# A change to a kernel

A Trainium2 kernel in Tile. Each change is traced through the code before it is run; then its result is given, and at the end why.

## The inputs

From the reference program:

~~~python
D_MODEL = 1024
BATCH = 1
SEQ = 256
DEPTH = 2
GRID_W = 64
CTX_LEN = 256
D_FF = ((8 * D_MODEL // 3 + 255) // 256) * 256
HALF_STEP = 0.5
N_MOD = 9
RMS_EPS = 1e-6
NEG_INF = -1e30
CONV_CH = D_MODEL // 4
CONV_K = 3
POOL_CH = D_MODEL // 4
POOL_WINDOWS = (2, 4, 8, 16)
POOL_GROUP = POOL_CH // 4
NA_HEAD_DIM = 64
NA_CH = D_MODEL // 2
NA_HEADS = NA_CH // NA_HEAD_DIM
NA_KH_MAX = 8
NA_KW = 16
NA_QC = 16
NA_KB = NA_QC + NA_KW - 1
D_MIX = CONV_CH + POOL_CH + NA_CH
OFF_B = CONV_CH
OFF_C = 2 * CONV_CH
OFF_P = 3 * CONV_CH
OFF_Q = 3 * CONV_CH + POOL_CH
OFF_K = OFF_Q + NA_CH
OFF_V = OFF_K + NA_CH
D_IN = OFF_V + NA_CH
DEPTH_2 = 1
D_MIX_2 = D_MODEL
RET_HEADS = 4
RET_DK = 128
RET_DV = 128
RET_CHUNK = 128
NSA_HEADS = 8
NSA_KV_GROUPS = 2
NSA_HPG = NSA_HEADS // NSA_KV_GROUPS
NSA_DH = 64
CMP_LEN = 32
CMP_STRIDE = 16
CMP_HID = 256
SEL_BLOCK = 64
SEL_TOPN = 16
WINDOW = 512
Q_BLOCK = 128
FORCED_SCORE = 1e9
ROPE_THETA = 10000.0
PEER_HEADS = 8
PEER_NKEYS = 128
def setup_inputs(seed=0):
    out = dict(first_inputs(seed))
    for name, value in second_inputs(seed + 1).items():
        if name != "x":
            out[name + "_2"] = value
    return out
def setup_inputs(seed=0):
    import zlib
    import numpy as np
    out = dict(_drawn_inputs(seed))
    spreads = {}
    factors = {'b_mod': 3.187,
     'norm_g': 4.059,
     'rpb': 8.0,
     'b_ada_2': 3.094,
     'g_norm_mix_2': 7.786,
     'pe_cmp_k_2': 8.0,
     'pe_cmp_v_2': 7.004,
     'w_cmp_k1_2': 3.443,
     'b_cmp_k1_2': 8.0,
     'w_cmp_k2_2': 3.182,
     'b_cmp_v1_2': 41.377,
     'g_norm_ffn_2': 6.626,
     'g_norm_final_2': 7.736}
    for name, (base, spread) in spreads.items():
        noise = np.random.default_rng([zlib.crc32(name.encode()), seed]).standard_normal(out[name].shape)
        drawn = base * np.exp(spread * noise) if base else spread * noise
        out[name] = __import__('jax').numpy.asarray(drawn.astype(out[name].dtype))
    for name, factor in factors.items():
        out[name] = (out[name] * factor).astype(out[name].dtype)
    return out
~~~

## The kernel

This version passes the check below. Parts that the changes do not touch are left out, as marked.

~~~python
from contextlib import ExitStack
import numpy as np
import concourse.bass as bass
import concourse.tile as tile
from concourse import mybir
F32 = mybir.dt.float32
F32R = mybir.dt.float32r
BF16 = mybir.dt.bfloat16
U32 = mybir.dt.uint32
AF = mybir.ActivationFunctionType
OP = mybir.AluOpType
AX = mybir.AxisListType
P = 128
S = 256
D = 1024
KD = D // P
# ... lines 17 to 26 left out
def shape_constants():
# ... lines 28 to 33 left out
    st = np.clip(qc - 8, 0, 48)
# ... lines 35 to 39 left out
    for g, w in enumerate((2, 4, 8, 16)):
# ... lines 41 to 84 left out
def lay_out(i):
# ... lines 86 to 94 left out
    def cols(v):
# ... lines 96 to 98 left out
    a["xin"] = ca(xx.reshape(2, S, KD, P).transpose(3, 0, 2, 1).reshape(P, 2 * KD * S))
    a["cv"] = np.stack([np.asarray(i["c"])[0], np.asarray(i["c_ctx"]), np.asarray(i["c_2"])[0]])
    a["cvt"] = ca(np.stack([np.asarray(i["c"])[0], np.asarray(i["c_ctx"])]).reshape(2, KD, P).transpose(2, 1, 0).reshape(P, 2 * KD))
    a["wmod0"] = ca(np.asarray(i["w_mod"])[0][:, :2 * D].reshape(KD, P, 2 * D))
    a["wmod"] = ca(np.asarray(i["w_mod"]).transpose(0, 2, 1).reshape(2, 72, P, D))
    a["wada"] = ca(np.asarray(i["w_ada_2"])[0].T.reshape(48, P, D))
    a["bmod"] = cols(i["b_mod"])
    a["bada"] = cols(np.asarray(i["b_ada_2"])[0])
    a["gn"] = np.concatenate([cols(i["norm_g"]), cols(i["final_g"]), cols(np.asarray(i["g_norm_mix_2"])[0]),
                              cols(np.asarray(i["g_norm_ffn_2"])[0])], 1)
    w1 = fm(np.asarray(i["ffn_w_in"]).reshape(4, D, 2 * DFF)).reshape(4, 2, NF, P, D)
    a["w1"] = ca(w1.transpose(0, 2, 1, 3, 4).reshape(4, 2 * NF, P, D))
    a["w2"] = fm(np.asarray(i["ffn_w_out"]).reshape(4, DFF, D))
# ... lines 112 to 123 left out
    a["pools"] = cols(i["pool_scale"])
# ... lines 125 to 132 left out
    a["win2t"] = ca(np.concatenate([vs, vw, gt], 1).reshape(KD, P, 280).transpose(1, 0, 2).reshape(P, KD * 280))
# ... lines 134 to 140 left out
    a["bc1"] = cols(np.stack([np.asarray(i["b_cmp_k1_2"])[0], np.asarray(i["b_cmp_v1_2"])[0]]))
# ... lines 142 to 145 left out
    a["wdn"] = ca(np.asarray(i["peer_down_2"])[0].reshape(P, P, KD, P).transpose(1, 3, 2, 0).reshape(P, P, D))
    a["wup"] = np.asarray(i["peer_up_2"])[0].reshape(P, P, D)
    a["gfin"] = np.asarray(i["g_norm_final_2"])[0] if np.asarray(i["g_norm_final_2"]).ndim > 1 else np.asarray(i["g_norm_final_2"])
    a["gfin"] = a["gfin"].reshape(1, D)
    a["con1"] = np.concatenate(list(CON1.values()), 1)
    a["conb"] = np.concatenate(list(CONB.values()), 1)
    a["con2"] = np.concatenate(list(CON2.values()), 1)
    return a
RG_YIELD = (1,)
MIX2_ORDER = [(s[0], int(s[1])) for s in "r0 q0 q1 c0 q2 c1 c2 q3 c3 c4 r1 c5 c6 c7 r2 r3".split()]
# ... lines 156 to 162 left out
class Stream:
    def __init__(self, nc, ahead, split_ahead):
        self.nc, self.units, self.pos, self.loaded, self.done = nc, [], 0, 0, 0
# ... lines 166 to 168 left out
        self.last = {}
        self.busy = 0
        self.held = False
    def add(self, label, ap, split=True):
        self.units.append((label, ap, ap.shape[-1], split))
    def ring(self, start, raw, hl):
        self.rings.append((start, raw, hl))
    def index(self, *label):
        return [u[0] for u in self.units].index(label)
    def free(self, which, u):
        return u < 0 or (u < self.done if which == 1 and self.units[u][3] else u < self.busy)
    def buf(self, i, which):
        r = [x for x in self.rings if x[0] <= i][-1][which]
        j = min(range(len(r)), key=lambda j: self.last.get((which, r[j][0]), -1))
        key = (which, r[j][0])
        if not self.free(which, self.last.get(key, -1)):
            return None
        self.last[key] = i
        return r[j][1]
    def load(self, upto):
        while self.loaded < min(upto, len(self.units)):
            i = self.loaded
            _, ap, n, _ = self.units[i]
            raw = self.buf(i, 1)
            if raw is None:
                return
            self.nc.sync.dma_start(raw[:, :n], ap)
            self.raws[i] = raw
            self.loaded += 1
    def split(self, upto):
        nc = self.nc
        while self.done < min(upto, len(self.units)):
            i = self.done
            self.load(i + 1)
            label, _, n, split = self.units[i]
            if i not in self.raws:
                return
            if split:
                hl = self.buf(i, 2)
                if hl is None:
                    return
                if hl.shape[-1] == SPLIT:
                    o = 8 if wide(label) else 0
                    hl = hl[:, o:o + 2048].rearrange("p (a n) -> p a n", a=2)
                raw = self.raws.pop(i)
                nc.scalar.activation(hl[:, 0, :n], raw[:, :n], AF.Copy)
                if i in (1, 2) or label[0] == "wdn" or (label[0] == "win2f" and label[1] > 7 or label[0] == "win2r" or label[:2] == ("winf", 1) and label[2] in (0, 4, 11) or label[0] == "wout2" and label[1] < 5):
                    nc.gpsimd.tensor_tensor(hl[:, 1, :n], raw[:, :n], hl[:, 0, :n].bitcast(F32), OP.subtract)
                else:
                    nc.vector.tensor_tensor(hl[:, 1, :n], raw[:, :n], hl[:, 0, :n].bitcast(F32), OP.subtract)
                self.hls[i] = hl
            self.done += 1
    def take(self, labels):
        self.busy = self.pos
        us = [self.next(*l, hold=True) for l in labels]
        return us
    def next(self, *label, hold=False):
        i = self.pos
        if not hold:
            self.busy = i
        assert self.units[i][0] == label, (self.units[i][0], label)
        self.pos += 1
        self.split(i + 1)
        assert self.done > i, (label, self.last, self.busy)
        if not self.held:
            self.split(i + 1 + self.split_ahead)
        self.load(i + 1 + self.ahead)
        if not self.units[i][3]:
            return self.raws.pop(i)
        return self.hls.pop(i)
def build(tc, I, out, dbg=None):
    with ExitStack() as ctx:
        Build(ctx, tc, I, out, dbg or {}).run()
class Build:
    def __init__(self, ctx, tc, I, out, dbg):
        self.ctx, self.tc, self.nc, self.I, self.out, self.dbg = ctx, tc, tc.nc, I, out, dbg
    def dump(self, name, ap):
        if name in self.dbg:
            self.nc.sync.dma_start(self.dbg[name], ap)
    def mm3(self, o, wh, wl, xh, xl, start, stop):
        mm = self.nc.tensor.matmul
# ... lines 250 to 266 stand in the diff
        return b
    def split2(self, dst, src):
        nc = self.nc
        nc.scalar.activation(dst[0], src, AF.Copy)
        nc.vector.tensor_tensor(dst[1], src, dst[0].bitcast(F32), OP.subtract)
    def run(self):
        nc, tc, ctx, I = self.nc, self.tc, self.ctx, self.I
        ctx.enter_context(tc.manual_schedule())
        base = ctx.enter_context(tc.tile_pool(name="base", bufs=1))
        psum = ctx.enter_context(tc.tile_pool(name="psum", bufs=1, space=bass.MemoryType.PSUM))
        self.bank = [psum.tile([P, 512], F32, name=f"bank{b}") for b in range(8)]
        self.X = base.tile([P, 2, KD, S], F32, name="X")
        self.Hh = base.tile([P, 2, KD, S], F32R, name="Hh")
        self.Hl = base.tile([P, 2, KD, S], F32R, name="Hl")
        raw = [base.tile([P, 1024], F32, name=f"raw{j}") for j in range(2)]
        base.tile([P, 56], F32, name="gap0")
        hl = [base.tile([P, SPLIT], F32R, name=f"hl{j}") for j in range(2)]
        self.con1 = base.tile([P, N1], F32, name="con1")
        self.mad2 = base.tile([P, 48], F32, name="mad2")
        self.half = base.tile([P, 4], F32, name="halfc")
        base.tile([P, 16], F32, name="gap1")
        self.sm = ctx.enter_context(tc.tile_pool(name="small", bufs=2))
        self.W = Stream(nc, 5, 3)
        self.plan()
        fb = ExitStack()
        fbp = fb.enter_context(tc.tile_pool(name="fb", bufs=1))
        self.G = fbp.tile([P, 2, 8, 512], F32R, name="G")
        self.Gh, self.Gl = self.G[:, 0], self.G[:, 1]
        self.raws = [("r0", raw[0]), ("r1", raw[1]), ("r2", fbp.tile([P, 1024], F32, name="raw2"))]
        fbp.tile([P, 56], F32, name="gap2")
        self.hls = [("h0", hl[0]), ("h1", hl[1])]
        self.hls += [(f"h{j}", fbp.tile([P, SPLIT], F32R, name=f"hl{j}")) for j in (2, 3)]
        W = self.W
        W.ring(0, self.raws, self.hls)
        cc = self.np_cc = base.tile([P, KD, 2], F32, name="cc")
        nc.sync.dma_start(cc.rearrange("p k c -> p (k c)"), I["cvt"])
        nc.sync.dma_start(self.con1, I["con1"])
        nc.vector.memset(self.half, -0.5)
        self.C = {k: self.con1[:, o:o + n] for k, (o, n) in OFF1.items()}
        self.ring = [0, 1, 2, 3, 4, 5]
        self.np = fb.enter_context(tc.tile_pool(name="norm", bufs=2))
        self.gn = self.np.tile([P, 72], F32, name="gn", bufs=1)
        nc.sync.dma_start(self.gn, I["gn"])
        with tc.tile_pool(name="mod", bufs=2) as mp:
            with tc.tile_pool(name="first", bufs=8) as self.fm:
                self.mods_setup(mp)
            self.first_block()
            self.need(2, 5)
        self.second_mix()
        self.peer(fb)
    def plan(self):
        I, W = self.I, self.W
        def ffn(l, w):
            n = 2 * l + w
            for fp, (f0, f1) in enumerate(FPARTS):
                for f in range(2 * f0, 2 * f1):
                    W.add(("w1", n, f), I["w1"][n, f])
                for d in range(8):
                    W.add(("w2", n, fp, d), I["w2"][n, d][:, f0 * P:f1 * P])
        for l in range(2):
            ffn(l, 0)
            for f in list(range(12, 16)):
                W.add(("winf", l, f), I["winf"][l, f])
            for k in range(4):
                W.add(("winv", l, k), I["winv"][l, k])
            for f in MIX_LINS[l]:
                W.add(("winf", l, f), I["winf"][l, f])
            for d in range(8):
                W.add(("wout", l, d), I["wout"][l, d])
            ffn(l, 1)
        w2t = I["win2t"].rearrange("p (k n) -> p k n", k=8)
        heads = lambda *fs: [W.add(("win2f", f), I["win2f"][f]) for f in fs]
        wide = lambda a, k: W.add(("win2r", a, k), I["win2r"][a, k])
        heads(4, 5, 6, 7)
        for k0, k1 in ((0, 3), (3, 6), (6, 8)):
            W.add(("win2t", k0), w2t[:, k0:k1].rearrange("p k n -> p (k n)"))
        for what, n in MIX2_ORDER:
            if what == "q":
                heads(n)
            elif what == "r":
# ... lines 347 to 362 left out
    def mods_setup(self, mp):
# ... lines 364 to 375 left out
        jobs = [(0, jt) for jt in range(72)] + [(1, jt) for jt in range(72)] + [(2, jt) for jt in range(48)]
        self.jobs, self.jload, self.jdone = jobs, 16, 16
        self.wm = {}
        self.rate, self.credit = 1.0, 0.0
    def first_mods(self):
        nc, I, W = self.nc, self.I, self.W
        cs = self.fm.tile([P, KD, 4], F32R, name="cs", bufs=1)
# ... lines 383 to 385 left out
        def x_in(a):
            nc.sync.dma_start(self.X[:, a].rearrange("p k t -> p (k t)"), I["xin"][:, a * KD * S:(a + 1) * KD * S])
# ... lines 388 to 390 left out
        for k in range(KD):
            w = self.fm.tile([P, 2 * D], F32, name=f"wn{k}", tag="w0", bufs=5)
            for h in range(1 if k < KD - 2 else 2):
                c = slice(0, 2 * D) if k < KD - 2 else slice(h * D, (h + 1) * D)
                nc.sync.dma_start(w[:, c], I["wmod0"][k][:, c])
            ws.append(w)
        W.load(3)
# ... lines 398 to 400 left out
        for d in range(KD):
            self.sq(d)
        self.stats(0)
        self.stats(1)
        for k in range(KD):
            for h in range(2):
                hl = parts[(2 * k + h) % 4]
                w = ws[k][:, h * D:(h + 1) * D]
                self.split2((hl[:, 0], hl[:, 1]), w)
                for n in range(2):
                    o = self.bank[2 * h + n][:4]
                    for a in range(2):
                        nc.tensor.matmul(o, cs[:, k], hl[:, a, n * 512:(n + 1) * 512], start=k + a == 0, stop=k == KD - 1 and a == 1)
            if k == 2:
                self.bcast(0)
                self.bcast(1)
        W.split(3)
        row = self.fm.tile([P, 2 * D], F32, name="row", tag="w0", bufs=5)[:4]
# ... lines 419 to 430 left out
        nc.vector.scalar_tensor_tensor(m[:, :, 8:], m[:, :, 8:], 1.0, self.gn[:, 0:8].unsqueeze(1).broadcast_to((P, 2, 8)),
                                       op0=OP.add, op1=OP.mult)
        W.load(6)
    def dot(self, l, jt, w):
        nc = self.nc
        junk = self.mp.tile([P, D], BF16, name=f"junk{l}_{jt}", tag="junk", bufs=1)
        if l == 2:
            outs = [(2, self.mad2[:, jt:jt + 1])]
        else:
            outs = [(c, self.mall[:, l, c, jt:jt + 1]) for c in ((0, 1) if l == 0 or jt < 40 else (0,))]
        for c, o in outs:
            nc.vector.scalar_tensor_tensor(junk, w, 1.0, self.cb[c], op0=OP.mult, op1=OP.mult, accum_out=o)
    def load_c(self, j, tag):
        nc = self.nc
        t = self.cb[j] = self.mp.tile([P, D], F32, name=f"cb{j}", tag=tag, bufs=1)
        nc.sync.dma_start(t, self.I["cv"][j:j + 1, :].broadcast_to((P, D)))
        return lambda: nc.scalar.activation(t, t, AF.Silu)
    def more(self, pool, end, n=2, stagger=False):
        W = self.W
        self.nmore = getattr(self, "nmore", 0) + 1
        new = [(f"m{self.nmore}_{j}", pool.tile([P, SPLIT], F32R, name=f"hm{self.nmore}_{j}", bufs=1)) for j in range(n)]
        e = W.index(*end)
        W.ring(W.done, self.raws, self.hls + new)
        if stagger:
            W.ring(e - 4, self.raws, self.hls)
            W.ring(e - 2, self.raws, new)
        W.ring(e, self.raws, self.hls)
    def tick(self):
        if self.jdone >= len(self.jobs):
            return
        self.credit += self.rate
        while self.credit >= 1.0:
            self.credit -= 1.0
            if self.jdone < len(self.jobs):
                self.job()
    def job(self):
        nc, mp, I = self.nc, self.mp, self.I
        while self.jload < min(self.jdone + 2, len(self.jobs)):
            l, jt = self.jobs[self.jload]
            t = mp.tile([P, D], F32, name=f"wm{l}_{jt}", tag="wm", bufs=2)
            nc.sync.dma_start(t, I["wada"][jt] if l == 2 else I["wmod"][l, jt])
            self.wm[self.jload] = t
            self.jload += 1
        while self.silu_c:
            self.silu_c.pop()()
        l, jt = self.jobs[self.jdone]
        w = self.wm.pop(self.jdone)
        self.jdone += 1
        if l == 2 and jt == 0:
            self.load_c(2, "cb1")()
        self.dot(l, jt, w)
        if jt % 8 == 7:
            self.finish_mod(l, jt // 8)
    def finish_mod(self, l, i):
        nc = self.nc
        if l < 2:
            for c in ((0, 1) if (l == 0 or i < 5) else (0,)):
                m = self.mall[:, l, c, i * 8:(i + 1) * 8]
                nc.vector.tensor_tensor(m, m, self.bmod[:, l, i * 8:(i + 1) * 8], OP.add)
                if i % 3 == 1:
                    g = self.gn[:, (l * 3 + i // 3) * 8:(l * 3 + i // 3 + 1) * 8]
                    nc.vector.scalar_tensor_tensor(m, m, 1.0, g, op0=OP.add, op1=OP.mult)
                if i in (2, 8):
                    nc.vector.tensor_scalar(m, m, 0.5, None, op0=OP.mult)
        else:
            m = self.mad2[:, i * 8:(i + 1) * 8]
            nc.vector.tensor_tensor(m, m, self.mada[:, i * 8:(i + 1) * 8], OP.add)
            if i in (1, 4):
                g = self.gn[:, 56:64] if i == 1 else self.gn[:, 64:72]
                nc.vector.scalar_tensor_tensor(m, m, 1.0, g, op0=OP.add, op1=OP.mult)
                if i == 1:
                    nc.vector.tensor_tensor(m, m, self.gn[:, 48:56], OP.mult)
    def need(self, l, i):
        last = (0, 72, 144)[l] + i * 8 + 8
        while self.jdone < last:
            self.job()
    def mod(self, l, c, i):
        self.need(l, i)
        if l == 2:
            return self.mad2[:, i * 8:(i + 1) * 8]
        return self.mall[:, l, c, i * 8:(i + 1) * 8]
    def norm(self, T, l, i):
        self.nT, self.nl, self.ni = T, l, i
        self.ndouble = l == 2 and i == 0
        self.nacc = self.np.tile([P, 512], F32, name="nacc", tag="nacc", bufs=1)
        self.nlast = self.np.tile([P, 512], F32, name="nlast", tag="nlast", bufs=1)
        self.nrow = {}
        self.nsq, self.nadd = [self.nlast], self.nc.gpsimd
# ... lines 519 to 528 stand in the diff
            if T == 512 and half is None:
                dst = dst.rearrange("p (a t) -> p a t", a=2)
            nc.scalar.activation(dst, x, AF.Square, scale=sc)
            if 0 < d < KD - 1:
                self.nadd.tensor_tensor(acc, last, acc, OP.add)
# ... lines 534 to 559 stand in the diff
        nc = self.nc
        nc.vector.tensor_scalar(ms, src, scale, EPS, op0=OP.mult, op1=OP.add)
        w = r.shape[-1]
        nc.gpsimd.tensor_tensor(r, ms, self.half[:, :w], OP.pow)
    def chunk(self, half, k):
        nc, T = self.nc, self.nT
        cond = half if T == 512 else 0
# ... lines 567 to 579 stand in the diff
        for k in range(k0, k1):
            nxt = self.chunk(half, k)
            if rest:
# ... lines 583 to 603 stand in the diff
                    if k == 5:
# ... lines 605 to 610 stand in the diff
        if step is None:
            self.tick()
        b = self.next_bank() if bank is None else bank
        for k in range(KD):
            xh, xl = self.h_(T, k)
            ks = slice(k * P, (k + 1) * P)
            self.mm3(self.bank_(b, T) if T == 256 else self.bank_(b, T).rearrange("p (a t) -> p a t", a=2),
                     u[:, 0, ks], u[:, 1, ks], xh, xl, k == 0, k == KD - 1)
            if step is not None:
                step(k)
        return b
    def tail(self, label, nk, T, gate, last=True, order=None, rest=None):
        nc = self.nc
        def evac(b, d, half):
            if half is None and T == 512:
                evac(b, d, 0)
                evac(b, d, 1)
                return
            x = self.x_(T, d, half)
            g = gate(half or 0)
            nc.vector.scalar_tensor_tensor(x, self.bank_(b, T, half), g[:, d:d + 1], x, op0=OP.mult, op1=OP.add)
        def run(us, bs, half, rest=None):
            for n, k in enumerate(order or range(nk)):
                if rest is not None and n < rest[1]:
                    next(rest[0], None)
                elif rest is not None:
                    for _ in rest[0]:
                        pass
                gh, gl = self.g_(T, k, half)
                for u, b in zip(us, bs):
# ... lines 641 to 647 stand in the diff
            if d0 >= nfull:
                break
            us = W.take([(*label, d) for d in range(d0, d1)])
            for d in late:
                self.sq(d)
            bs = [self.next_bank() for _ in us]
            run(us, bs, None, rest if d0 == 0 else None)
            if not last or d0 < 2:
                self.tick()
            for d, b in zip(range(d0, d1), bs):
# ... lines 658 to 672 stand in the diff
        W.load(W.pos + 6)
        self.sq(4)
        bs = [self.next_bank() for _ in us]
        for j, d in enumerate(range(5, 8)):
            run(us[j:j + 1], bs[j:j + 1], 0)
            evac(bs[j], d, 0)
            self.sq(d, 0)
        run(us[0:1], bs[0:1], 1)
        self.stats(0)
        run(us[1:2], bs[1:2], 1)
        evac(bs[0], 5, 1)
        self.sq(5, 1)
        self.bcast(0)
        self.chunks(0, 0, 4)
        run(us[2:3], bs[2:3], 1)
        evac(bs[1], 6, 1)
        self.sq(6, 1)
        evac(bs[2], 7, 1)
        self.sq(7, 1)
        self.chunks(0, 4, 6)
    def ffn(self, l, w, T, nxt, fp, early=False):
        nc = self.nc
        n = 2 * l + w
        i = 2 * w
        def glu(f, ba, bb):
            s = fp.tile([P, 512], F32, name="silu", tag="silu")[:, :T]
            nc.scalar.activation(s, self.bank_(ba, T), AF.Silu)
            nc.vector.tensor_tensor(s, s, self.bank_(bb, T), OP.mult)
            self.split2(self.g_(T, f), s)
        for fpi, (f0, f1) in enumerate(FPARTS):
            f = f0
            if fpi == 0:
                bs = self.group([("w1", n, j) for j in range(3)], T, early)
                glu(0, bs[0], bs[1])
                glu(1, bs[2], self.lin(("w1", n, 3), T))
                f = 2
            while f < f1:
                ba = self.lin(("w1", n, 2 * f), T)
                bb = self.lin(("w1", n, 2 * f + 1), T)
                glu(f - f0, ba, bb)
                f += 1
            last = fpi == 2
            if last:
                self.norm(T, *nxt)
            self.tail(("w2", n, fpi), f1 - f0, T, lambda c: self.mod(l, c, 3 * i + 2), last)
    def first_block(self):
        nc = self.nc
        self.chunks(0, 0, KD)
        X2 = self.X.rearrange("p a k t -> p (a k t)")
        mods = lambda l, i: lambda c: self.mod(l, c, i)
        with self.tc.tile_pool(name="f0", bufs=2) as fp:
            self.more(fp, ("winf", 0, 12), stagger=True)
            self.ffn(0, 0, 512, (0, 1), fp, early=True)
        self.dump("x_f0", X2)
        self.mixer(0, 512)
        with self.tc.tile_pool(name="f1", bufs=2) as fp:
            self.more(fp, ("winf", 1, 12), stagger=True)
            self.norm(512, 0, 2)
            self.tail(("wout", 0), 8, 512, mods(0, 5), order=MIX_ORDER[0])
            self.dump("x_m0", X2)
            self.ffn(0, 1, 512, (1, 0), fp)
            self.dump("x_l0", X2)
            self.ffn(1, 0, 512, (1, 1), fp)
        self.mixer(1, 256)
        with self.tc.tile_pool(name="f2", bufs=2) as fp:
            self.more(fp, ("win2f", 4))
            self.norm(256, 1, 2)
            self.tail(("wout", 1), 8, 256, mods(1, 5), order=MIX_ORDER[1])
            self.dump("x_m1", X2)
            self.ffn(1, 1, 256, (2, 0), fp)
    def mixer(self, l, T):
        nc, tc, I = self.nc, self.tc, self.I
        nseg = T // S
        ntt = T // P
        MH, ML = self.Gh, self.Gl
        with tc.tile_pool(name=f"mix{l}", bufs=2) as p:
            K = p.tile([P, 4, 512], F32, name="K", bufs=1)
            V = p.tile([P, 4, 512], F32, name="V", bufs=1)
            Q = p.tile([P, 4, T], F32, name="Q", bufs=1)
            conb = p.tile([P, NB], F32, name="conb", bufs=1)
# ... lines 753 to 764 left out
            bs.append(self.lin(("winf", l, 15), 512))
            for j, b in enumerate(bs):
                nc.scalar.activation(K[:, j], self.bank[b], AF.Copy)
            bs = [self.next_bank() for _ in range(4)]
            for kp in range(4):
                u = self.W.next("winv", l, kp)
                for k2 in range(2):
                    k = 2 * kp + k2
                    ks = slice(k2 * 512, (k2 + 1) * 512)
                    for t in range(4):
                        c = slice((t % 2) * P, (t % 2 + 1) * P)
                        hh, hl = self.Hh[:, t // 2, k, c], self.Hl[:, t // 2, k, c]
# ... lines 777 to 779 left out
                        nc.tensor.matmul(o, hl, u[:, 0, ks], start=False, stop=k == KD - 1)
            for t, b in enumerate(bs):
# ... lines 782 to 786 left out
            for j in range(4):
                for kind in ("x", "c") if T == 512 else ("x",):
                    for qt in range(2):
                        for h in (2 * j, 2 * j + 1):
                            items.append((kind, h, qt))
# ... lines 792 to 802 left out
            def pool_sums(pc, b):
# ... lines 804 to 812 left out
                hi = slice(64, P)
                lo = slice(0, 64)
                add(sa[:, :, 1:L], vp[:, :, 0:L - 1], vp[:, :, 1:L])
                q4 = hi if pc == 0 else slice(0, P)
# ... lines 817 to 824 left out
            def pool(pc):
                ic = C["icnt"][:, pc * S:(pc + 1) * S].unsqueeze(1).broadcast_to((P, nseg, S))
                def mean(sl, n):
                    sr, m = sums[pc][n], sums[pc][2]
                    nc.vector.tensor_tensor(m[sl, :, 8:S + 8], sr[sl, :, 8:S + 8], ic[sl], OP.mult)
# ... lines 830 to 832 left out
                todo.extend([lambda: mean(slice(0, 64), 1), lambda: mean(slice(64, P), 2), rest,
# ... lines 834 to 859 left out
            def gate(ci, t, bb):
                todo.extend([lambda: nc.vector.tensor_tensor(t["out"], t["out"], v3(self.bank_(bb, T)), OP.mult),
                             lambda: self.split2([v3(a) for a in self.g_(T, ci)], t["out"])])
            def lin(f, b):
                return self.lin(("winf", l, f), T, step, b)
            if T == 512:
# ... lines 866 to 870 left out
                gate(0, t, lin(2, 0))
# ... lines 872 to 874 left out
                todo.append(lambda: pool_in(1, b))
# ... lines 876 to 880 left out
                gate(1, t, bb)
            else:
# ... lines 883 to 887 left out
                todo.append(lambda: pool_in(1, b))
# ... lines 889 to 893 left out
                gate(0, t, lin(2, (0, 0)))
                bh = lin(1, (2, 0))
                t = conv(1, bh, lin(5, (2, 1)))
                gate(1, t, lin(3, (1, 0)))
# ... lines 898 to 901 left out
    def attention(self, l, p, C, Q, K, V, bias, items, T):
# ... lines 903 to 923 left out
        def score(i):
            for i in (i, i + 1):
                kind, h, qt = items[i]
                L = 512 if kind == "x" else 256
                pr = slice((h % 2) * 64, (h % 2) * 64 + 64)
# ... lines 929 to 932 left out
        def soft(i):
# ... lines 934 to 942 left out
            else:
                nc.vector.tensor_reduce(st[:, 0:1], o, axis=AX.X, op=OP.max)
# ... lines 945 to 962 left out
        def pv(i):
# ... lines 964 to 973 left out
            if i % 4 == 2:
                src = ot_b[:, q4 * 256:(q4 + 1) * 256]
                gh, gl = self.Gh[:, 4 + h // 2], self.Gl[:, 4 + h // 2]
                c0 = 256 if kind == "c" else 0
                self.split2((gh[:, c0:c0 + 256], gl[:, c0:c0 + 256]), src)
# ... lines 979 to 1002 left out
    def second_mix(self):
        nc, tc, I, W = self.nc, self.tc, self.I, self.W
        T = S
        with tc.tile_pool(name="mix2", bufs=1) as p:
            Xc = self.X[:, 1].rearrange("p k t -> p (k t)")
# ... lines 1008 to 1010 left out
            Xf = self.X.rearrange("p a k t -> p a (k t)")
            Hf = [H[:, 1].rearrange("p k t -> p (k t)").rearrange("p (a n) -> p a n", a=2) for H in (self.Hh, self.Hl)]
# ... lines 1013 to 1034 left out
            def rope(b, dst, kind, scale=1.0, out=None):
                src = p.tile([P, T], F32, name="rsrc", tag="rsrc", bufs=3)
                nc.scalar.activation(src, self.bank[b][:, :T], AF.Copy, scale=scale)
                def rest():
                    o = self.bank[self.next_bank()][:, :T] if out is None else out
# ... lines 1040 to 1044 left out
                late.append(rest)
# ... lines 1046 to 1054 left out
            def tokens(u, k, c0, n, o):
                for t in range(2):
                    hh, hl = [H[:, 0, k, t * P:(t + 1) * P] for H in (self.Hh, self.Hl)]
                    nc.tensor.matmul(o[t], hh, u[:, 0, c0:c0 + n], start=k == 0, stop=False)
                    nc.tensor.matmul(o[t], hh, u[:, 1, c0:c0 + n], start=False, stop=False)
                    nc.tensor.matmul(o[t], hl, u[:, 0, c0:c0 + n], start=False, stop=k == KD - 1)
# ... lines 1061 to 1066 left out
            IM = []
# ... lines 1068 to 1070 left out
            def blocks(kv):
                Y = p.tile([P, 2, T], F32, name=f"Y{kv}")
# ... lines 1073 to 1076 left out
                IM.append((p.tile([P, 16, 2, 15], F32, name=f"IM{kv}"), Y))
# ... lines 1078 to 1101 left out
            def second(kv, hid):
                o = ho[kv][:, 320:384]
                for g in range(2):
                    gs = slice(g * 64, (g + 1) * 64)
# ... lines 1106 to 1118 left out
            def hidden(kv):
                hs = p.tile([P, T], F32, name="rsrc", tag="rsrc", bufs=3)
                nc.scalar.activation(hs[:60], ho[kv][:60, :256], AF.Copy)
                def rest():
                    o = ho[kv][:, 256:320].rearrange("p (c n) -> p c n", c=2)
                    for hc in range(2):
                        nc.tensor.matmul(o[:, hc, :30], hs[:60, hc * P:(hc + 1) * P], twice[:60], start=True, stop=True)
# ... lines 1126 to 1129 left out
                    late.append(lambda: second(kv, hid[kv]))
                late.append(rest)
            for kv in range(2):
                hid.append(p.tile([P, 2, 2, 1 + 3 * kv, 16], F32, name=f"hid{kv}"))
# ... lines 1134 to 1181 left out
            for n, f in enumerate((8, 12, 9, 13, 10, 14, 11, 15)):
                u = W.next("win2f", f)
                o = self.bank[n % 2][:, :T]
                for k in range(KD):
                    xh, xl = self.h_(T, k)
                    ks = slice(k * P, (k + 1) * P)
                    self.mm3(o, u[:, 0, ks], u[:, 1, ks], xh, xl, k == 0, k == KD - 1)
# ... lines 1189 to 1204 left out
            self.tail(("wout2",), 8, T, lambda c: self.mod(2, 0, 2), order=(0, 1, 4, 5, 6, 2, 3, 7), rest=(rest(), 5))
# ... lines 1206 to 1208 left out
            self.dump("x_s", self.X[:, 0].rearrange("p k t -> p (k t)"))
            self.ring = [0, 1, 2, 3, 4, 5]
            self.pq = self.group([("wpq", f) for f in range(4)], T)
    def nsa(self, p, C, NQ, KS, VT, GT, KC, VC):
# ... lines 1213 to 1217 left out
        for qt in range(2):
            scb = [sc_b[g][:, :64].rearrange("p (h n) -> p h n", h=4) for g in range(2)]
            for g in range(2):
                for j in range(4):
                    gs = slice(g * 64, (g + 1) * 64)
# ... lines 1223 to 1231 left out
            nc.vector.tensor_reduce(st[:, 0], ev, axis=AX.X, op=OP.max)
# ... lines 1233 to 1235 left out
            nc.vector.tensor_reduce(st[:, 1], ev, axis=AX.X, op=OP.add)
# ... lines 1237 to 1240 left out
            ces.append(e)
# ... lines 1242 to 1246 left out
        def score(i):
# ... lines 1248 to 1251 left out
            for b in range(2):
                for g in range(2):
                    gs = slice(g * 64, (g + 1) * 64)
# ... lines 1255 to 1327 left out
    def retention(self, p, C, RQ, RK, RV, RG):
# ... lines 1329 to 1341 left out
        def value(h):
            o, s = out(h), ss.pop(h)
            hs = slice(h * P, (h + 1) * P)
            nc.tensor.matmul(o[:, :P], s[:, :P], RV[:, 0, hs], start=True, stop=True)
            nc.tensor.matmul(o[:, P:S], s[:, P:S], RV[:, 0, hs], start=True, stop=False)
            nc.tensor.matmul(o[:, P:S], s[:, S:], RV[:, 1, hs], start=False, stop=True)
# ... lines 1348 to 1374 left out
        for st in stages:
            if st is None:
# ... lines 1377 to 1380 left out
    def peer(self, fb):
        nc, tc, I, W = self.nc, self.tc, self.I, self.W
        T = S
        ident = self.C["ident"]
        xd = tc.dram_tile([P, 2 * D], F32, name="xd")
        Xf = self.X.rearrange("p a k t -> p a (k t)")
# ... lines 1387 to 1396 left out
        def expert(e, between=None):
# ... lines 1398 to 1400 left out
            for k in range(KD):
                xh, xl = self.h_(T, k)
                ks = slice(k * P, (k + 1) * P)
                self.mm3(o, u[:, 0, ks], u[:, 1, ks], xh, xl, k == 0, k == KD - 1)
                if between is not None and k % 2:
# ... lines 1406 to 1416 left out
        with tc.tile_pool(name="topk", bufs=1) as p:
            xt = p.tile([P, 2, D], F32, name="xt", tag="cand0")
            for t in range(2):
                for d0 in (0, 4):
                    b = 6 + d0 // 4
                    for d in range(4):
                        nc.tensor.transpose(self.bank[b][:, d * P:(d + 1) * P], self.X[:, 0, d0 + d, t * P:(t + 1) * P], ident)
# ... lines 1424 to 1439 left out
            for f in range(16):
                if f + 4 < 16:
                    bs.append(self.lin(("wpq", f + 4), T))
# ... lines 1443 to 1448 left out
            while spare is not None and e < NSA - 4:
# ... lines 1450 to 1452 left out
                while spare is not None and spare > 0:
                    c = next(top, None)
                    spare = None if c is None else spare - c
# ... lines 1456 to 1494 left out
        def place(g, e):
            bv = self.bank[wb[g % 3]].rearrange("p (t e) -> p e t", e=P)
            ts = slice(4 * g, 4 * g + 4)
# ... lines 1498 to 1540 left out
    def topk(self, p, iota, SC, SEL):
# ... lines 1542 to 1583 left out
        for a in range(2):
            for t in range(2):
# ... lines 1586 to 1593 left out
                nc.vector.tensor_reduce(SEL[:, a, t], flat, axis=AX.X, op=OP.add)
# ... lines 1595 to 1598 left out
        for t in range(2):
            nc.vector.tensor_reduce(ss[t][:, 0], w[t], axis=AX.X, op=OP.add)
# ... lines 1601 to 1605 left out
    def finish(self, slots, xd, pp):
        nc, I, W = self.nc, self.I, self.W
        acc = [[self.bank[4 + 2 * t + c] for c in range(2)] for t in range(2)]
        cs = {}
        Hx = self.Hh[:, 0].rearrange("p k t -> p (k t)")
# ... lines 1611 to 1620 left out
        def ends():
            nc.sync.dma_start(SA[:, :2048], xd)
            nc.sync.dma_start(gf, I["gfin"].broadcast_to((P, D)))
# ... lines 1624 to 1629 left out
        def up(e, u, t, c, outer=False):
            ts = slice(t * P, (t + 1) * P)
# ... lines 1632 to 1651 left out
        for t in range(2):
# ... lines 1653 to 1655 left out
            for n in range(2):
                c = slice(n * 512, (n + 1) * 512)
                nc.vector.tensor_tensor(tmp[:, c], acc[t][n], gab[:, c], OP.mult)
                nc.vector.tensor_tensor(xt[:, t, c], xt[:, t, c], tmp[:, c], OP.add)
                nc.scalar.activation(tmp[:, c], xt[:, t, c], AF.Square, scale=D ** -0.5, accum_out=st[:, n:n + 1])
# ... lines 1661 to 1663 left out
            for n in range(2):
                c = slice(n * 512, (n + 1) * 512)
# ... lines 1666 to 1670 left out
def kernel(**inputs):
# ... lines 1672 to 1677 left out
    out = nc.dram_tensor("out_0_dram", (S, D), F32, kind="ExternalOutput").ap()
# ... lines 1679 to 1681 left out
    return r.results[0]["out_0_dram"].reshape(1, S, D)
~~~

## The check

Each version is built for the chip and then run in the instruction-level simulator with its race detector on. The run must end, and the outputs must be finite and agree with the reference within bounds. A version can fail by a data race, a semaphore race, a deadlock, NaN or inf, wrong values, a read of memory that it has not written, or a refusal by the build. The simulator fills memory that was never written with NaN and refuses most reads of bytes that still belong to an earlier tile. Tile gives a tile its slot at its first write; tiles of one tag take their slots in the order in which the code first writes them, while other ready work may be reordered; a deadlock over slots is found when the kernel is built.

## Change 1, to the kernel above

~~~diff
--- before.py
+++ after.py
@@ -250,17 +250,21 @@
         mm(o, wh, xh, start=start, stop=False)
         mm(o, wh, xl, start=False, stop=False)
         mm(o, wl, xh, start=False, stop=stop)
+    def part(self, A, T, k, half):
+        if T == 512:
+            return A[:, :, k, :] if half is None else A[:, half, k, :]
+        return A[:, 0, k, :] if half is None else A[:, 0, k, half * P:(half + 1) * P]
     def x_(self, T, d, half=None):
-        return self.X[:, :, d, :] if T == 512 and half is None else self.X[:, half or 0, d, :]
+        return self.part(self.X, T, d, half)
     def h_(self, T, k, half=None):
-        return [H[:, :, k, :] if T == 512 and half is None else H[:, half or 0, k, :] for H in (self.Hh, self.Hl)]
+        return [self.part(H, T, k, half) for H in (self.Hh, self.Hl)]
     def g_(self, T, k, half=None):
-        c = slice(0, T) if half is None else slice(half * S, half * S + S)
+        c = slice(0, T) if half is None else slice(half * T // 2, (half + 1) * T // 2)
         return [G[:, k, c] for G in (self.Gh, self.Gl)]
     def bank_(self, b, T, half=None):
         if isinstance(b, tuple):
-            b, half = b
-        return self.bank[b][:, :T] if half is None else self.bank[b][:, half * S:half * S + S]
+            return self.bank[b[0]][:, b[1] * S:b[1] * S + S]
+        return self.bank[b][:, :T] if half is None else self.bank[b][:, half * T // 2:(half + 1) * T // 2]
     def next_bank(self):
         b = self.ring[0]
         self.ring = self.ring[1:] + self.ring[:1]
@@ -519,10 +523,10 @@
     def sq(self, d, half=None):
         nc, T = self.nc, self.nT
         x = self.x_(T, d, half)
-        sl = slice(0, T) if half is None else slice(half * S, half * S + S)
+        sl = slice(0, T) if half is None else slice(half * T // 2, (half + 1) * T // 2)
         jobs = [(sl, 1.0)]
         if self.ndouble:
-            jobs.append((slice(S, 2 * S), self.gn[:, 48 + d:49 + d]))
+            jobs.append((slice(S + sl.start, S + sl.stop), self.gn[:, 48 + d:49 + d]))
         for sl, sc in jobs:
             acc, last = self.nacc[:, sl], (self.nlast if d == KD - 1 else self.nsq[d % len(self.nsq)])[:, sl]
             dst = acc if d == 0 else last
@@ -534,26 +538,31 @@
     def stats(self, half):
         nc = self.nc
         st = self.bank[6][:, half * 8:half * 8 + 4]
-        nset = 4 if self.ndouble else 2
-        for j in range(nset):
-            c0 = half * S + j * P
+        hs = self.nT // 2
+        n = hs // P
+        cols = [half * hs + j * P for j in range(n)]
+        if self.ndouble:
+            cols += [S + c for c in cols]
+        for j, c0 in enumerate(cols):
             nc.tensor.matmul(st[:, j:j + 1], self.nacc[:, c0:c0 + P], self.C["ones"][:, 0:1], start=True, stop=False)
             nc.tensor.matmul(st[:, j:j + 1], self.nlast[:, c0:c0 + P], self.C["ones"][:, 0:1], start=False, stop=True)
         ms = self.sm.tile([P, 8], F32, name="ms", tag="ms")
         r = self.sm.tile([P, 8], F32, name="rstd", tag="rstd")
-        self.rpow(r[:, 0:2], ms[:, 0:2], st[:, 0:2], 1.0 / D)
-        order = [0, 1]
+        self.rpow(r[:, 0:n], ms[:, 0:n], st[:, 0:n], 1.0 / D)
+        order = list(range(n))
         if self.ndouble:
-            nc.vector.tensor_tensor(ms[:, 2:4], r[:, 0:2], r[:, 0:2], OP.mult)
-            nc.vector.tensor_tensor(ms[:, 4:6], ms[:, 2:4], st[:, 2:4], OP.mult)
-            self.rpow(r[:, 2:4], ms[:, 6:8], ms[:, 4:6], 1.0 / D)
-            nc.vector.tensor_tensor(r[:, 2:4], r[:, 2:4], r[:, 0:2], OP.mult)
-            order = [2, 3, 0, 1]
+            nc.vector.tensor_tensor(ms[:, 2:3], r[:, 0:1], r[:, 0:1], OP.mult)
+            nc.vector.tensor_tensor(ms[:, 4:5], ms[:, 2:3], st[:, 1:2], OP.mult)
+            self.rpow(r[:, 2:3], ms[:, 6:7], ms[:, 4:5], 1.0 / D)
+            nc.vector.tensor_tensor(r[:, 2:3], r[:, 2:3], r[:, 0:1], OP.mult)
+            order = [2, 0]
         R = self.bank[7]
-        self.nrow[half] = R[:, half * S:half * S + S], [r[:, o:o + 1] for o in order]
+        self.nrow[half] = R[:, half * hs:(half + 1) * hs], [r[:, o:o + 1] for o in order]
     def bcast(self, half):
         R, cols = self.nrow[half]
-        rows = [R[:, :P], R[:, P:]] + ([self.bank[7][:, S + j * P:S + (j + 1) * P] for j in range(2)] if self.ndouble else [])
+        rows = [R[:, j * P:(j + 1) * P] for j in range(self.nT // S)]
+        if self.ndouble:
+            rows.append(self.bank[7][:, S + half * P:S + (half + 1) * P])
         for o, c in zip(rows, cols):
             self.nc.tensor.matmul(o, c.broadcast_to((P, P)), self.C["ident"], start=True, stop=True)
     def rpow(self, r, ms, src, scale):
@@ -567,13 +576,11 @@
         s1 = self.mod(self.nl, cond, 3 * self.ni + 1)[:, k:k + 1]
         s0 = self.mod(self.nl, cond, 3 * self.ni)[:, k:k + 1]
         R = self.nrow[half][0]
-        t = self.np.tile([P, S], F32, name="ht", tag="ht", bufs=3)
+        t = self.np.tile([P, S], F32, name="ht", tag="ht", bufs=3)[:, :T // 2]
         x = self.x_(T, k, half)
         nc.vector.scalar_tensor_tensor(t, x, s1, R, op0=OP.mult, op1=OP.mult)
         hh, hl = self.h_(T, k, half)
         nc.scalar.activation(hh, t, AF.Identity, bias=s0)
-        if self.ndouble:
-            nc.vector.scalar_tensor_tensor(x, x, self.gn[:, 48 + k:49 + k], self.bank[7][:, S:], op0=OP.mult, op1=OP.mult)
         return lambda: nc.vector.scalar_tensor_tensor(hl, t, s0, hh.bitcast(F32), op0=OP.add, op1=OP.subtract)
     def chunks(self, half, k0, k1):
         rest = None
@@ -583,21 +590,25 @@
                 rest()
             rest = nxt
         rest()
+    def rescale(self):
+        for k in range(KD):
+            x = self.x_(self.nT, k)
+            self.nc.vector.scalar_tensor_tensor(x, x, self.gn[:, 48 + k:49 + k], self.bank[7][:, S:], op0=OP.mult, op1=OP.mult)
     def group(self, labels, T, early=False):
         W = self.W
         W.held = True
         us = W.take(labels)
         W.held = False
         bs = [self.next_bank() for _ in us]
-        for half in range(T // S):
-            if half == T // S - 1:
+        for half in range(2):
+            if half == 1:
                 W.split(W.pos + W.split_ahead)
             for k in range(KD):
                 xh, xl = self.h_(T, k, half)
                 for u, b in zip(us, bs):
                     ks = slice(k * P, (k + 1) * P)
                     self.mm3(self.bank_(b, T, half), u[:, 0, ks], u[:, 1, ks], xh, xl, k == 0, k == KD - 1)
-                if T == 512 and half == 0:
+                if half == 0:
                     if k == 2 and not early:
                         self.stats(1)
                         self.chunks(0, 6, KD)
@@ -605,6 +616,8 @@
                         if not early:
                             self.bcast(1)
                         self.chunks(1, 0, KD)
+        if self.ndouble:
+            self.rescale()
         return bs
     def lin(self, label, T, step=None, bank=None):
         u = self.W.next(*label)
@@ -641,7 +654,7 @@
                     ks = slice(k * P, (k + 1) * P)
                     self.mm3(self.bank_(b, T, half), u[:, 0, ks], u[:, 1, ks], gh, gl, n == 0, n == nk - 1)
         W = self.W
-        nfull = 5 if last and T == 512 else 8
+        nfull = 5 if last else 8
         late = ()
         first = 3 if order and T == S else 2
         for d0, d1 in ((0, first), *((d, d + 1) for d in range(first, 8))):
@@ -658,15 +671,6 @@
                 evac(b, d, None)
             late = range(d0, d1) if last else ()
         if not last:
-            return
-        if T == 256:
-            W.busy = W.pos
-            W.split(W.pos + 4)
-            W.load(W.pos + 6)
-            self.sq(7)
-            self.stats(0)
-            self.bcast(0)
-            self.chunks(0, 0, KD)
             return
         us = W.take([(*label, d) for d in range(5, 8)])
         W.split(W.pos + 3)
~~~

### Trace

1. The diff, hunk by hunk:
   - `part`, `x_`, `h_`: at T = 256 a half now means 128 columns of segment 0.
   - `g_`: a half is T//2 columns of G. `bank_`: tuple banks keep 256-column halves; integer banks use T//2.
   - `sq`: half slices of T//2 in `nacc`/`nlast`; the doubled job is shifted by S.
   - `stats`: per-half column list, bank 6, tags `ms`/`rstd`. `bcast`: rows in bank 7.
   - `chunk`: `ht` sliced to T//2, and the in-chunk rescale of X removed. `rescale` is added and called at the end of `group`.
   - `group`: always two halves, with the second normalisation inside half 0.
   - `tail`: `nfull = 5` whenever `last`; the T == 256 ending is removed, so T = 256 runs the three-unit split ending.

2. Does T = 512 keep its old numbers? `half * T // 2` gives 0 and 256. In `stats`, hs = 256, n = 2, cols are 0,128 or 256,384, and `r[:, 0:2]` is used. `bcast` has `self.nT // S` = 2 rows. `t[:, :256]` is the whole tile. All match the removed forms, so the blocks at T = 512 are unaffected.

3. Tuple banks in `bank_`: `lin(2, (0, 0))` at T = 256 gives `bank[0][:, 0:256]`, and (2, 1) gives `bank[2][:, 256:512]`, as before. Closed.

4. T = 256 `stats`, ordinary norm: hs = 128, n = 1, cols = [0] or [128]. `st` is bank 6 columns 0:4 or 8:12. One `rpow` writes `r[:, 0:1]`, and `nrow` is `bank[7][:, 0:128]` or `[128:256]`. `bcast` has 256//256 = 1 row. R, x and t are all 128 wide in `chunk`.

5. T = 256, doubled: cols = [0, 256] then [128, 384]. `sq` with half 1 adds slice(384, 512), which agrees. `st[:, 0:1]` and `st[:, 1:2]` are both written before `rpow` and the product reading `st[:, 1:2]`. `ms[:, 2:3]`, `ms[:, 4:5]` and `ms[:, 6:7]` each have a writer or are destinations. `order = [2, 0]` pairs R with the combined factor and bank 7 column S + half*128 with r0. VectorE operands carry one PSUM tensor each; GpSimd `pow` takes SBUF only. Legal.

6. Is `rescale` late enough and its input complete? It reads `bank[7][:, 256:512]`. `bcast(0)` in `tail` wrote 256:384 and `bcast(1)` in `group` wrote 384:512. The `chunks` of both halves that read unscaled X are traced before it. The first group of the second mix is in a left-out part, but nothing printed contradicts this order.

7. PSUM flags in two halves: the Trainium skill's PSUM page says `first_mm` clears bits over the whole bank, not data. In `group`, half 0 ends at k = 7 before half 1 starts with `k == 0`. In `tail`, each bank's half 0 group ends before `run(us[0:1], bs[0:1], 1)`. No two groups stay open in one bank. In `stats`, each column's pair closes before the next starts. Closed.

8. Stream buffers: with `more(fp, ("win2f", 4))` there are 4 + 2 = 6 split buffers. `W.take` of d = 5, 6, 7 sets `busy` to the unit of d = 5, holding three; `W.split(W.pos + 3)` wants three more, and `buf` returns None if one is held. The following `group` sets `busy` past the tail's units, so three labels find buffers. Even four labels on a ring of four fit once older units are free. The assert is not expected to fire.

9. `chunk` selects modulation by `cond = half if T == 512 else 0`, so T = 256 with half 1 still reads condition 0. Does `evac` do likewise? Its lines, unchanged, are `x = self.x_(T, d, half)` and `g = gate(half or 0)`. Previously T = 256 only reached it with `half` None, giving gate(0).

10. Now at T = 256 the ending runs `evac(bs[j], d, 0)` for d = 5, 6, 7, then `evac(bs[0], 5, 1)`, `evac(bs[1], 6, 1)` and `evac(bs[2], 7, 1)`. The half-1 calls ask `gate(1)`, the context condition, for columns 128:256 of the main segment.

11. First such call: `self.tail(("wout", 1), 8, 256, mods(1, 5), ...)`, with `last` defaulting to True. `gate(1)` is `self.mod(1, 1, 5)`, returning `self.mall[:, 1, 1, 40:48]`; d = 5 takes column 45. Who writes it? `dot` for l = 1 writes `(0, 1) if l == 0 or jt < 40 else (0,)`, so jt = 45 writes c = 0 only. `finish_mod` also excludes c = 1 at i = 5. `need(1, 5)` runs the jobs but none of them supplies that column.

12. Did anything earlier need it? At T = 512 with l = 1, indices are i = 0, 1, 2 for `ffn(1, 0)` and 3, 4 for norm (1, 1), all with jt < 40. That explains the omission, and makes the new read the first one of these columns. The allocation of `mall` is in left-out `mods_setup`; the printed writers never cover it.

13. What does the read yield? The `mod` pool opens after base, small, fb and norm and before any pool has closed, so if `mall` sits there its bytes have no earlier tile and hold NaN. The multiply-add writes `bank * NaN + x` into `X[:, 0, 5, 128:256]`. `sq(5, 1)` squares that, GpSimd adds it into `nacc`, the ones matmul in `stats(1)` sums it, and every token of the second half becomes NaN, reaching the output. A left-out clearing of `mall` would turn this into wrong finite values.

14. The later `ffn(1, 1)` tail repeats the fault with `mod(1, 1, 8)`, columns 69 to 71, also unwritten. The second mix tail uses `lambda c: self.mod(2, 0, 2)`, which ignores c and is sound.

15. Weighing: the layout, banks, stream and doubled norm close. The gate of half 1 at T = 256 is certain on every schedule and is met in the layer-1 mixer tail. The expected first symptom is NaN from never-written modulation columns, ahead of an explicit unwritten-read report or a finite mismatch.

Verdict before the run: it produces NaN or inf (chance of passing: 3 in 100).

### Result

The version read memory that it had not written, or went out of bounds.

~~~text
RuntimeError: Attempt to read data for sbuf tensor mall_110 (id: 22) accessed memory that's uninitialized
~~~

## Trying a fix

Steps 9 to 12 already found this fault. The message names `mall_110` (id 22), the modulation tensor in which step 11 finds column 45 of condition 1 unwritten for layer 1. A repair must keep condition 0 for both halves at T = 256, as `chunk` does with `cond`; `evac` serves every such tail.

~~~diff
--- before.py
+++ after.py
@@ -641,5 +641,5 @@
                 return
             x = self.x_(T, d, half)
-            g = gate(half or 0)
+            g = gate((half or 0) if T == 512 else 0)
             nc.vector.scalar_tensor_tensor(x, self.bank_(b, T, half), g[:, d:d + 1], x, op0=OP.mult, op1=OP.add)
         def run(us, bs, half, rest=None):
~~~

Both halves at T = 256 now ask for `gate(0)`, whose columns `dot` and `finish_mod` write, in the `wout` tail and in `ffn(1, 1)`; T = 512 is unchanged. No tile or buffer is added. The remaining risk is a second fault hidden so far: in the `wout2` tail the left-out lines set the ring, and a ring holding bank 6 or 7 would now meet `stats(0)` or `bcast(0)` while `run` is still at work. Stream buffers there are likewise unseen. Chance of passing: 77 in 100.

The patched version passed the check.

The pass confirms that condition 0 gives the written gate for both halves at T = 256, and that no second fault follows in simulation; the patched version was not run on a chip. The patch cures the fault, adds no order and gives up no part of the change. The forecast's worry about bank 6 or 7 in the `wout2` tail guessed at left-out lines, and the check found no such conflict. The printed code shows no other place to mend.

## Why change 1 failed

Rule, from the code: at T = 256 a half is a token range of segment 0, so its condition is 0, as `cond = half if T == 512 else 0` already has it. In the kernel before the change `evac(b, d, None)` gave gate(0) for all columns at T = 256, which protected these lines.

A chip would also be harmed (not run): for d = 5 to 7 it would scale the update of half the tokens by whatever the bytes held, and even a filled c = 1 gate would be the wrong one.

The trace in hindsight. The verdict had the right cause but the wrong first symptom. Steps 9 to 11 decided it.

Step 15 is false in "NaN from never-written modulation columns, ahead of an explicit unwritten-read report": the run stopped at the read. Step 13's chain of NaN to the output was therefore not reached.

Step 13 rested on left-out `mods_setup`; the result settles its doubt, since no clearing covered the bytes read. Step 8 assumed what the left-out group of the second mix needs, and step 6 leaned on that left-out part; the pass of the patched version supports both in simulation. Step 14's second read, in `ffn(1, 1)`, has the same cause, and the patched version does not have it.

To carry over. When a change makes a half index mean tokens of one segment instead of a segment, check each use of that index as a condition, the gate as well as the norm, and which condition columns are written for that layer. In this run the simulator reported the read of columns that no instruction had written at the read itself, before any NaN could spread.
